# A change to a kernel

A Trainium2 kernel in raw Bass. Each change is traced through the code before it is run; then its result is given, and at the end why.

## The inputs

From the reference program:

~~~python
D_MODEL = 1024
BATCH = 1
SEQ = 256
DEPTH = 2
GRID_W = 64
CTX_LEN = 256
HEAD_DIM = 64
ATTN_HEADS = 8
KV_HEADS = 2
Q_PER_KV = ATTN_HEADS // KV_HEADS
ATTN_WIDTH = ATTN_HEADS * HEAD_DIM
KV_WIDTH = KV_HEADS * HEAD_DIM
WINDOW = 128
BLOCK = 128
FOURIER_GROUPS = 4
FOURIER_GROUP_DIM = 64
FOURIER_WIDTH = FOURIER_GROUPS * FOURIER_GROUP_DIM
CONV_GROUPS = 4
CONV_WIDTH = 256
CONV_TAPS = 3
MIX_WIDTH = ATTN_WIDTH + FOURIER_WIDTH + CONV_WIDTH
PROJ_SIZES = (ATTN_WIDTH, KV_WIDTH, KV_WIDTH, ATTN_WIDTH,
              FOURIER_WIDTH, FOURIER_WIDTH,
              CONV_WIDTH, CONV_WIDTH, CONV_WIDTH, CONV_WIDTH)
PROJ_WIDTH = 2 * ATTN_WIDTH + 2 * KV_WIDTH + 2 * FOURIER_WIDTH + 4 * CONV_WIDTH
ROPE_FREQS = HEAD_DIM // 4
ROPE_BASE = 10000.0
NORM_EPS = 1e-6
N_EVEN = (DEPTH + 1) // 2
N_ODD = DEPTH // 2
N_MOD = 9
D_FF = 2816
EPS = 1e-6
DA_HEADS = 4
DA_HD = 64
DA_VD = 2 * DA_HD
ML_HEADS = 4
ML_QK = 64
ML_V = 128
ML_CONV = 3
GLA_HEADS = 4
GLA_K = 128
CHUNK = 64
def setup_inputs(seed=0):
    out = dict(first_inputs(seed))
    for name, value in second_inputs(seed + 1).items():
        if name != "x":
            out[name + "_2"] = value
    return out
def setup_inputs(seed=0):
    import zlib
    import numpy as np
    out = dict(_drawn_inputs(seed))
    spreads = {}
    factors = {'b_mod': 3.092,
     'sink': 21.561,
     'conv_b': 8.0,
     'mlstm_conv_b_2': 3.831,
     'mlstm_norm_g_2': 3.322}
    for name, (base, spread) in spreads.items():
        noise = np.random.default_rng([zlib.crc32(name.encode()), seed]).standard_normal(out[name].shape)
        drawn = base * np.exp(spread * noise) if base else spread * noise
        out[name] = jnp.asarray(drawn.astype(out[name].dtype))
    for name, factor in factors.items():
        out[name] = (out[name] * factor).astype(out[name].dtype)
    return out
~~~

## The kernel

This version passes the check below. Parts that the changes do not touch are left out, as marked.

~~~python
import math
from contextlib import ExitStack
import numpy as np
import concourse.bass as bass
from concourse import mybir
F32 = mybir.dt.float32
U32 = mybir.dt.uint32
F32R = mybir.dt.float32r
ALU = mybir.AluOpType
ACT = mybir.ActivationFunctionType
AX = mybir.AxisListType
P = 128
D = 1024
KC = D // P
SEQ = 256
CTX = 256
NT = SEQ + CTX
# ... lines 18 to 22 left out
HEADS = 8
# ... lines 24 to 33 left out
LAM_INIT = 0.8 - 0.6 * math.exp(-0.3 * 0)
GLA_TAU = 16.0
# ... lines 36 to 42 stand in the diff
def shape_constants():
    c = {}
# ... lines 45 to 51 left out
        axis, half, f = (p % 64) // 32, (p % 32) // 16, p % 16
# ... lines 53 to 96 left out
        self.kind, self.rises, self.kw, self.start = kind, rises, kw, {}
    def at(self, name, k=0):
        return self.start.get(name, 0) + k
# ... lines 100 to 111 left out
HALF_NORM = {"ms_sum": 1, "rms_ready": 1, "diag_ready": 1, "rstd_ready": 1}
HALF_H = {"t_ready": KC, "hi_ready": KC, "h_ready": KC}
OUT_ORDER = (4, 5, 6, 7, 0, 1, 2, 3)
def plan():
    ph = []
    def add(kind, rises, **kw):
        ph.append(Phase(kind, rises, **kw))
    def gemm(w, col0, n, evac, tok=(0, NT), src="h", ks=(KC,), row0=0, fed=True, peel=False, sumsq=None, hper=0, order=tuple(range(KC)), rises=None, **kw):
        per = 2 if evac == "tok" else len(ks)
        r = gemm_rises(n, per, evac, fed, sumsq)
        for name, count in (rises or {}).items():
            r[name] = r.get(name, 0) + count
        host = None
        if hper:
            host = dict(queue[0])
            segs = hper * (n // 4)
            queue[0]["seg0"] += segs
            if queue[0]["seg0"] == queue[0]["segs"]:
                queue.pop(0)
            assert not queue or queue[0]["seg0"] < queue[0]["segs"]
            r.update({"mod_rows": segs, "mod_cols": segs, "mod_sum0": segs // 2, "mod_sum1": segs // 2, "mod_kept": segs})
        add("gemm", r, hper=hper, host=host, order=order, w=w, col0=col0, n=n, evac=evac, tok=tok, src=src, ks=ks,
            per=per, step=2 if evac == "tok" else 4, row0=row0, fed=fed, peel=peel or not fed, sumsq=sumsq, **kw)
    def squares(nt):
        add("squares", {"sq_ready": KC, "sq_used": KC - 1, "sums_clear": 1}, nt=nt)
    def norm(mode, nt, n=0, **kw):
# ... lines 138 to 157 left out
    for l in range(DEPTH):
        both = l < DEPTH - 1
        nt = NT if both else SEQ
        if l == 0:
            mod(2 * D // SEG)
            feed()
# ... lines 164 to 185 stand in the diff
        na, sets = 8 * tiles, tiles // 2
        add("mix1", {"v_T": 1, "v_sb": 1, "k_swapped": 1, "roped": 1, "gates_done": 1, "scores_ready": na, "negmax_ready": na,
# ... lines 188 to 190 left out
        if both:
            gemm(("w_out", l), 0, 4, "post", tok=(0, nt), dst=0, l=l, sumsq="y", hper=4, order=OUT_ORDER, clear=True, adds=4,
                 rises={"sq_used": 4, "sums_clear": 1})
# ... lines 194 to 203 stand in the diff
        if l:
            modvec(1, l, (0, 1, 2))
        def ffn(i, nt, hpers):
            w = ("ffn_w_in_2", l, i)
            if (l, i) == (0, 0):
                add("head", {"unit_done": 4, "w_hi": 4, "w_ready": 4, "c_done": 2, **{f"bank_free{b}": 1 for b in range(4)}, "ms_sum": 2, "rms_ready": 2,
                             "diag_ready": 2, "rstd_ready": 2, "added": 4, "presq": 4, "pre_added": 2, **HALF_H,
                             "sg_half": 4, "gh_hi": 4, "g_half": 2, "g_ready": 2}, w=w)
            else:
                norm("pre", nt, block=1, l=l, n=2 * i)
            for half in range(2):
                if (l, i, half) == (0, 0, 0):
                    gemm(w, 2 * P, 2 * FH - 4, "swiglu", tok=(0, nt), dst=2, hper=hpers[0])
# ... lines 217 to 219 left out
                gemm(("ffn_w_out_2", l, i), 0, KC, "resid", tok=(0, nt), src="g", ks=(6, 5), row0=half * FH, l=l, g=2 * i,
                     sumsq="resid" if half else None, fed=not (last and i and half), peel=i and half, hper=hpers[2 * half + 1])
# ... lines 222 to 268 left out
def build_program(nc, t, const, out):
    phases, total = plan()
    seen = {}
    with ExitStack() as stack:
# ... lines 273 to 283 left out
        def over(name, base, at, shape, dt=F32):
            return nc.alloc_sbuf_tensor_at(name, shape, dt, offset=base_of[base] + 4 * at)
        resid = over("resid", "resid", 0, [P, KC, NT])
# ... lines 287 to 299 left out
        h_hi = over("h_hi", "hT", 0, [P, KC, NT], F32R)
        h_lo = over("h_lo", "mixT", 0, [P, KC, NT], F32R)
# ... lines 302 to 313 left out
        modT = [sb(f"modT{i}", [P, 24 if i < 2 else 72, 2]) for i in range(4)]
        modA = [sb(f"modA{i}", [P, 2 if i < 2 else 6, KC, 2]) for i in range(4)]
        ps = stack.enter_context(nc.psum_tensor("ps", [P, 8, BANK], F32))
        epsc = sb("epsc", [P, 1])
        work = vtok[:, :, :].rearrange("p a d -> p (a d)")
        sq = work[:, 0:1024].rearrange("p (s n) -> p s n", n=NT)
        sqsum, diag = work[:, 1024:1536], work[:, 1536:2048]
        sg = work[:, 2560:3584].rearrange("p (s n) -> p s n", n=NT)
# ... lines 322 to 327 stand in the diff
        wfbd = over("wfbd", "wfbd", 0, [P, 4, P])
        sinkb = sb("sinkb", [P, DEPTH * HEADS])
        nsink = sb("nsink", [P, DEPTH * HEADS])
        dlam = sb("dlam", [P, 4 * HD])
        small = sb("small", [P, 256])
# ... lines 333 to 337 left out
        def S(name):
            if name not in sems:
                sems[name] = stack.enter_context(nc.semaphore(name))
            return sems[name]
        def up(ins, name, times=1, by=1):
            seen[name] = seen.get(name, 0) + times * by
            return ins.then_inc(S(name), by)
# ... lines 345 to 379 left out
        def turns(eng, n, step, peel=False):
# ... lines 381 to 394 left out
        def hosted(p, j, js):
            k = p.kw
            every = k["step"] // k["hper"] if k["hper"] else 0
            return j // every if every and len(js) == k["step"] and j % every == 0 else None
# ... lines 399 to 409 left out
        def vectors(eng, rows, parts):
            k = 0
            for name, n in parts:
                eng.dma_start(rows[k:k + n, :], t[name]).then_inc(S("rows_in" if rows is rows1 else "consts_in"), 16)
                k += n
        def sp_setup(eng, p):
# ... lines 416 to 420 left out
            first = next(q for q in phases if q.kind == "mod")
# ... lines 422 to 449 left out
        def sp_segment(eng, p, i, per_turn, x):
            m = p.kw["host"] or p.kw
            blk, l = m["block"], m["l"]
            w = (t["w_mod"], t["ada_w_2"])[blk][l].rearrange("(k p) n -> p k n", p=P)
            b = (t["b_mod"], t["ada_b_2"])[blk]
            par = x % 2
            cols = bass.ds((i * per_turn + (m["seg0"] + x)) * SEG, SEG)
            before = p.at(f"mod_sum{par}") + x // 2
            if before or not isinstance(i, int):
                eng.wait_ge(S(f"mod_sum{par}"), i * (per_turn // 2) + before)
            eng.dma_start(modw[:, par], w[:, :, cols]).then_inc(mod_full[par], 16)
            eng.dma_start(modb[0:2, par, :], b[l:l + 1, cols].broadcast_to([2, SEG])).then_inc(mod_full[par], 16)
# ... lines 462 to 467 left out
        def sp_fetch(eng, p):
            eng.wait_ge(S("added"), p.at("added"))
# ... lines 470 to 476 left out
        def sp_four(eng, p, w, cols):
            w3 = w.rearrange("(k p) n -> p k n", p=P)
            for n, col in enumerate(cols):
# ... lines 480 to 483 left out
        def sp_cross(eng, p):
            sp_four(eng, p, weight(("w_out", p.kw["l"])), [(4 + n) * P for n in range(4)])
        def sp_head(eng, p):
            sp_four(eng, p, weight(p.kw["w"]), [(n // 2) * P + (n % 2) * D_FF for n in range(4)])
        def sp_gemm(eng, p):
            k = p.kw
            w, ks, u0, per, step = weight(k["w"]), k["ks"], p.at("unit_done"), k["per"], k["step"]
            w3 = w.rearrange("(k p) n -> p k n", p=P)
            if u0 == first_deep:
# ... lines 493 to 501 stand in the diff
                        if u >= STAGE:
# ... lines 503 to 506 left out
                        elif k["evac"] == "tok":
                            col = i * (4 * P) + (k["col0"] + (2 * j + s) * P)
                        else:
                            col = i * (4 * P) + (k["col0"] + j * P)
# ... lines 511 to 516 stand in the diff
                    eng.wait_ge(S("out_sb"), 2 * tile + half + 1)
                    eng.dma_start(out[tile * P:(tile + 1) * P, half * 512:half * 512 + 512],
# ... lines 519 to 563 left out
        def pe_norm(eng, p):
# ... lines 565 to 568 left out
            eng.wait_ge(S("sq_used"), p.at("sq_used"))
# ... lines 570 to 576 left out
            for v in range(nt // SEQ):
                eng.wait_ge(S("diag_ready"), p.at("diag_ready", v + 1))
# ... lines 579 to 587 left out
        def pe_post_sums(eng, p, v, used, ready, k):
            eng.wait_ge(S("sq_used"), used)
# ... lines 590 to 592 left out
        def pe_pre_sums(eng, p, v):
            eng.wait_ge(S("pre_added"), p.at("pre_added", 2))
            pe_half_sums(v, [presq[:, 0, 0:SEQ], presq[:, 0, SEQ:NT]], True, False)
            eng.wait_ge(S("presq"), p.at("presq", 4))
            up(pe_half_sums(v, [presq[:, 3, 0:SEQ], presq[:, 3, SEQ:NT]], False, True), "ms_sum")
        def pe_half_rstd(eng, p, v, k):
            eng.wait_ge(S("diag_ready"), p.at("diag_ready", k))
            up(mm(rstd_of(v), onesPP, diag[:, v * SEQ:(v + 1) * SEQ], start=True, stop=True), "rstd_ready")
        W_X = (("hi", "hi"), ("hi", "lo"), ("lo", "hi"))
        def pe_cross(eng, p):
            u0 = p.at("unit_done")
            w_part, x_part = {"hi": w_hi, "lo": w_lo}, {"hi": h_hi, "lo": h_lo}
            for half in range(2):
                cols = slice(half * SEQ, (half + 1) * SEQ)
                for k in range(4):
# ... lines 608 to 610 left out
                    for n, c in enumerate(OUT_ORDER):
# ... lines 612 to 614 left out
                        if half and (k, n) == (0, 3):
                            for name in ("mod_sum1", "mod_kept"):
                                eng.wait_ge(S(name), p.at(name))
                            pe_post_sums(eng, p, 0, p.at("sq_used", 3), p.at("sq_ready", 4), 1)
# ... lines 619 to 621 left out
            pe_pre_sums(eng, p, 0)
            pe_half_rstd(eng, p, 0, 2)
            pe_post_sums(eng, p, 1, p.at("sq_used", 6), p.at("sq_ready", 8), 3)
        def pe_head(eng, p):
            u0 = p.at("unit_done")
            w_part, x_part = {"hi": w_hi, "lo": w_lo}, {"hi": h_hi, "lo": h_lo}
            for half in (1, 0):
                cols = slice(half * SEQ, (half + 1) * SEQ)
                for q in range(2):
                    bank = 2 * q + 1 - half
# ... lines 632 to 641 stand in the diff
                                          start=n + j == 0 and wp == xp, stop=n == KC - 1 and wp == "lo", skip_group_check=True)
                        if half and (q, n) == (0, 1):
                            for name in ("mod_sum1", "mod_kept"):
                                eng.wait_ge(S(name), p.at(name))
                            pe_post_sums(eng, p, 0, p.at("sq_used"), p.at("sq_ready"), 1)
# ... lines 647 to 649 left out
                if half:
                    pe_pre_sums(eng, p, 0)
# ... lines 652 to 668 stand in the diff
            a, b = k["tok"]
            ks, u0, per, step, evac = k["ks"], p.at("unit_done"), k["per"], k["step"], k["evac"]
            w_part = {"hi": w_hi, "lo": w_lo}
            x_part = {"hi": h_hi, "lo": h_lo} if k["src"] == "h" else {"hi": g_hi, "lo": g_lo}
            x_ready, x_chunks = ("h_ready", KC) if k["src"] == "h" else ("g_ready", FH)
            def weights(i, u):
                eng.wait_ge(S("w_ready"), i * (step * per) + (u + 1))
            order = k["order"]
            def operand(n):
                eng.wait_ge(S(x_ready), p.at(x_ready) - x_chunks + n + 1)
            def chunk(j, u, c, x, first, final):
                for wp, xp in W_X:
                    last = mm(ps[:, j, 0:b - a], w_part[wp][:, u % RING, c, :], x_part[xp][:, x, a:b],
                              start=first and wp == xp, stop=final and wp == "lo")
# ... lines 683 to 767 left out
        def act_square(eng, p, src, i, j, rounds):
            if p.at("sq_used") + j >= 2:
                eng.wait_ge(S("sq_used"), i * 4 + (p.at("sq_used") + j - 1))
            up(act(sq[:, j % 2, 0:src.shape[-1]], src, ACT.Square), "sq_ready", rounds)
        def act_norm(eng, p):
            nt, mode = p.kw["nt"], p.kw["mode"]
            rms = small[:, 204:204 + nt // P]
            act(small[:, 212:213], epsc[:, :], ACT.Sqrt)
            eng.wait_ge(S("ms_sum"), p.at("ms_sum", 1))
            up(act(rms, ps[:, 5, 0:nt // 2:64], ACT.Sqrt, scale=1.0 / D, bias=epsc[:, :]), "rms_ready")
            if mode == "pre":
                m = 2 * p.kw["block"] + p.kw["l"]
                for c in range(KC):
                    eng.wait_ge(S("t_ready"), p.at("t_ready", c + 1))
                    for v in range(nt // SEQ):
                        sh = modT[m][:, p.kw["n"] * 24 + c, v:v + 1]
# ... lines 784 to 789 stand in the diff
            eng.wait_ge(S("ms_sum"), p.at("ms_sum", k))
            up(act(half_roots(v)[0], half_sums(v)[:, 0:2 * 64:64], ACT.Sqrt, scale=1.0 / D, bias=epsc[:, :]), "rms_ready")
# ... lines 792 to 800 stand in the diff
            l, u0, used = p.kw["l"], p.at("unit_done"), p.at("sq_used")
            def keep(half, k):
                cols = slice(half * SEQ, (half + 1) * SEQ)
                eng.wait_ge(S("unit_done"), u0 + k + 1) if half else eng.wait_ge(S("x_done"), p.at("x_done", k + 1))
                if half == 0:
                    eng.wait_ge(S("sq_used"), used + k - 1)
                elif k >= 2:
                    eng.wait_ge(S("sq_used"), used + k + 2)
                up(act(sq[:, k % 2, cols], ps[:, k, cols], ACT.Square), "sq_ready")
                up(act_post_half(eng, p, l, k, 4 + k, half), f"bank_free{k}")
# ... lines 811 to 817 stand in the diff
                keep(0, k)
            act_half_root(eng, p, 0, 1)
            keep(1, 0)
            act_split(eng, u0 + 4)
# ... lines 822 to 824 left out
            act_split(eng, u0 + 5)
            pair_square(2)
# ... lines 827 to 832 stand in the diff
            for c in range(1, KC):
# ... lines 834 to 842 stand in the diff
            act_half_root(eng, p, 0, 2)
            for c in range(KC):
                act_half_high(eng, p, 0, c, 2, 0)
            eng.wait_ge(S("h_ready"), p.at("h_ready", KC))
            def gate(half, q):
                cols, bank = slice(half * SEQ, (half + 1) * SEQ), 2 * q + 1 - half
                eng.wait_ge(S("c_done"), p.at("c_done", q + 1)) if half else eng.wait_ge(S("unit_done"), u0 + 2 * q + 2)
                up(act(sg[:, q, cols], ps[:, bank, 0:SEQ], ACT.Silu), "sg_half")
            gate(1, 0)
            gate(1, 1)
# ... lines 853 to 875 stand in the diff
            if u >= RING:
                eng.wait_ge(S("unit_done"), i * turn + (u - RING + 1))
            up(act(w_hi[:, u % RING], slot, ACT.Copy), "w_hi", rounds)
        def act_feed(eng, p):
            for s in range(LEAD):
                act_split(eng, p.at("unit_done") + s)
        def act_high(p, c, x, nt, **kw):
            up(act(h_hi[:, c, 0:nt], x, ACT.Copy, **kw), "hi_ready")
        def act_presplit(eng, p):
            if p.kw["l"]:
# ... lines 886 to 888 left out
            if p.kw["l"] == 0:
                eng.wait_ge(S("roped2"), p.at("roped2"))
                eng.wait_ge(S("lam_e"), p.at("lam_e"))
                up(act(small[:, 162:164], small[:, 160:162], ACT.Exp), "lam_ready")
            up(act(parts[0][:, :, :], w[:, :, :], ACT.Copy), "small_hi")
        def act_gemm(eng, p):
            k = p.kw
            a, b = k["tok"]
# ... lines 897 to 944 left out
        V = nc.vector
# ... lines 946 to 949 left out
        def dve_setup(eng, p):
            for z in (svec[:, :, :, :], wfbd[:, :, :], modb[:, :, :], wgate[:, :, :], gateb[:, :], wlr[:, :, :]):
                V.memset(z, 0.0).then_inc(S("zeroed"), 1)
            V.memset(epsc[:, :], EPS).then_inc(S("eps_set"), 1)
# ... lines 954 to 1005 left out
        def dve_norm(eng, p):
            nt, mode = p.kw["nt"], p.kw["mode"]
            eng.wait_ge(S("rms_ready"), p.at("rms_ready", 1))
# ... lines 1009 to 1017 left out
            def scaled(c):
                if c >= 3:
                    eng.wait_ge(S("h_ready"), p.at("h_ready", c - 2))
                for v, cols in enumerate(halves):
                    if c == 0:
                        eng.wait_ge(S("rstd_ready"), p.at("rstd_ready", v + 1))
# ... lines 1024 to 1026 left out
            def low_part(c):
                eng.wait_ge(S("hi_ready"), p.at("hi_ready", c + 1))
# ... lines 1029 to 1039 left out
            for c in range(KC):
                for v, cols in enumerate(halves):
                    if c == 0:
                        eng.wait_ge(S("rstd_ready"), p.at("rstd_ready", v + 1))
                    up(V.scalar_tensor_tensor(hT[:, c, cols], resid[:, c, cols], cols1[:, FINAL_G + c:FINAL_G + c + 1],
                                              rstd_of(v), ALU.mult, ALU.mult), "normed")
            eng.wait_ge(S("normed"), p.at("normed", KC * (nt // SEQ)))
        def dve_half_diag(eng, p, v, k):
            rms, inv = half_roots(v)
            eng.wait_ge(S("rms_ready"), p.at("rms_ready", k))
            link(V.reciprocal(inv, rms))
            up(V.tensor_tensor(diag[:, v * SEQ:(v + 1) * SEQ].rearrange("p (a n) -> p a n", n=P), ident.unsqueeze(1).broadcast_to([P, 2, P]),
                               inv.unsqueeze(2).broadcast_to([P, 2, P]), ALU.mult), "diag_ready")
        def dve_add_pair(eng, p, v, n):
            y, r = (x[:, 2 * n:2 * n + 2, v * SEQ:(v + 1) * SEQ] for x in (big3, resid))
            link(V.tensor_tensor(y, y, rstd_of(v).unsqueeze(1).broadcast_to([P, 2, SEQ]), ALU.mult))
# ... lines 1056 to 1080 stand in the diff
            eng.wait_ge(S("rstd_ready"), p.at("rstd_ready", 1))
            for n in range(4):
                dve_add_pair(eng, p, 0, n)
# ... lines 1084 to 1097 stand in the diff
            for n in range(4):
                dve_add_pair(eng, p, 0, n)
            dve_half_diag(eng, p, 0, 2)
            eng.wait_ge(S("rstd_ready"), p.at("rstd_ready", 2))
            eng.wait_ge(S("added"), p.at("added", 4))
            dve_pre_half(eng, p, 0, 2, 0)
            def gated(half, q):
                cols, bank, n = slice(half * SEQ, (half + 1) * SEQ), 2 * q + 1 - half, 2 * (1 - half) + q + 1
# ... lines 1106 to 1110 left out
                up(V.tensor_tensor(gt[:, cols], sg[:, q, cols], ps[:, bank, SEQ:NT], ALU.mult), f"bank_free{bank}")
                eng.wait_ge(S(f"bank_free{bank}"), p.at(f"bank_free{bank}", 1))
                up(V.tensor_copy(g_hi[:, q, cols], gt[:, cols]), "gh_hi")
                eng.wait_ge(S("gh_hi"), p.at("gh_hi", n))
                up(V.tensor_tensor(g_lo[:, q, cols], gt[:, cols], g_hi[:, q, cols].bitcast(F32), ALU.subtract), "g_half" if half else "g_ready")
            gated(1, 0)
            gated(1, 1)
# ... lines 1118 to 1123 stand in the diff
            if what == "post_c":
# ... lines 1125 to 1148 stand in the diff
            up(V.tensor_tensor(w_lo[:, u % RING], arrival(u)[0], w_hi[:, u % RING].bitcast(F32), ALU.subtract), "w_ready", rounds)
        def dve_feed(eng, p):
            for s in range(LEAD):
                dve_split(eng, p.at("unit_done") + s)
        def dve_low(eng, p, n, c, nt):
            eng.wait_ge(S("hi_ready"), p.at("hi_ready", n + 1))
            up(V.tensor_tensor(h_lo[:, c, 0:nt], mixT[:, c, 0:nt], h_hi[:, c, 0:nt].bitcast(F32), ALU.subtract), "h_ready")
        def dve_presplit(eng, p):
# ... lines 1157 to 1159 left out
        def dve_gemm(eng, p):
            k = p.kw
            a, b = k["tok"]
# ... lines 1163 to 1165 left out
            def evacuate(i, j, rounds):
                if evac == "post" or evac in ("copy", "swiglu") and (j % 2) != (evac == "swiglu"):
                    return
                eng.wait_ge(S("unit_done"), i * turn + (u0 + j * per + per))
                if evac == "swiglu":
# ... lines 1171 to 1173 left out
                    cols = bass.ds(i * (2 * NT) + (k["dst"] + j // 2) * NT, n)
# ... lines 1175 to 1179 left out
                elif evac == "resid":
                    gate = modA[2 + k["l"]][:, :, :, :].rearrange("p s c v -> p (s c v)")
                    for v in range(n // SEQ):
                        cols = bass.ds(i * (4 * NT) + j * NT + v * SEQ, SEQ)
# ... lines 1184 to 1209 left out
        def pool_sums(eng, p, n, items, step):
            if p.at("ms_sum"):
                eng.wait_ge(S("ms_sum"), p.at("ms_sum"))
            up(nc.gpsimd.memset(sqsum[:, :], 0.0), "sums_clear")
            eng.wait_ge(S("sums_clear"), p.at("sums_clear", 1))
            for i, js, rounds in turns(eng, items - 1, step):
                for j in js:
                    eng.wait_ge(S("sq_ready"), i * step + (p.at("sq_ready") + j + 1))
                    if p.at("sq_used") + j:
                        eng.wait_ge(S("sq_used"), i * step + (p.at("sq_used") + j))
                    up(nc.gpsimd.tensor_tensor(sqsum[:, 0:n], sqsum[:, 0:n], sq[:, j % 2, 0:n], ALU.add), "sq_used", rounds)
# ... lines 1221 to 1223 left out
        def pool_add_square(eng, p, cols, slot, ready, used):
            eng.wait_ge(S("sq_ready"), ready)
            if used:
                eng.wait_ge(S("sq_used"), used)
            up(nc.gpsimd.tensor_tensor(sqsum[:, cols], sqsum[:, cols], sq[:, slot, cols], ALU.add), "sq_used")
        def pool_pairs(eng, p):
            for n in (1, 2):
                eng.wait_ge(S("presq"), p.at("presq", n + 1))
                if n == 2:
                    eng.wait_ge(S("pre_added"), p.at("pre_added", 1))
                up(nc.gpsimd.tensor_tensor(presq[:, 0, :], presq[:, 0, :], presq[:, n, :], ALU.add), "pre_added")
# ... lines 1235 to 1244 left out
        def pool_gemm(eng, p):
            k = p.kw
            if k["evac"] == "post":
                n = k["tok"][1] - k["tok"][0]
                if k["clear"]:
                    eng.wait_ge(S("unit_done"), p.at("unit_done", 1))
                    eng.wait_ge(S("ms_sum"), p.at("ms_sum"))
                    up(nc.gpsimd.memset(sqsum[:, :], 0.0), "sums_clear")
                    eng.wait_ge(S("sums_clear"), p.at("sums_clear", 1))
# ... lines 1254 to 1273 left out
        def conv3(x, y, taps, w, bias, sets, done=None):
# ... lines 1275 to 1292 left out
        def pe_mix1(eng, p):
# ... lines 1294 to 1325 left out
            def scores(m):
                for n in (2 * m, 2 * m + 1):
                    t_, h, k0, kt = items[n]
# ... lines 1329 to 1341 left out
            def values(n):
                t_, h, k0, kt = items[n]
                g = h // Q_PER_KV
                eng.wait_ge(S("probsT_sb"), p.at("probsT_sb", n + 1))
                if h == 0:
                    if t_ < 2:
                        eng.wait_ge(S("dft3_gated"), p.at("dft3_gated", 2))
                    else:
                        eng.wait_ge(S("att_kept"), p.at("att_kept", t_ - 1))
# ... lines 1351 to 1367 left out
            eng.wait_ge(S("att_kept"), p.at("att_kept", N // HEADS))
# ... lines 1369 to 1377 left out
        def act_mix1(eng, p):
# ... lines 1379 to 1395 left out
            def exps(n):
# ... lines 1397 to 1402 left out
                t_, h = items[n][0:2]
                if h == HEADS - 1:
                    eng.wait_ge(S("sink_args"), p.at("sink_args", t_ + 1))
                    e = esink[:, HEADS * t_:HEADS * t_ + HEADS]
# ... lines 1407 to 1413 left out
            for n in range(len(items)):
                exps(n)
                if n:
                    keep_T(n - 1)
                if n == HEADS - 1:
                    eng.wait_ge(S("dft3_gated"), p.at("dft3_gated", 2))
                    act_feed(eng, p)
                if n == HEADS + 3:
                    eng.wait_ge(S("conv_done"), p.at("conv_done", 1))
                    for c in range(4, KC):
                        act_high(p, c, mixT[:, c, 0:nt], nt)
            keep_T(len(items) - 1)
# ... lines 1426 to 1436 left out
        def dve_mix1(eng, p):
# ... lines 1438 to 1445 left out
            def gate_fourier():
                eng.wait_ge(S("gates_done"), p.at("gates_done"))
# ... lines 1448 to 1450 left out
            def maxima(n):
                t_, h, k0, kt = items[n]
# ... lines 1453 to 1460 left out
                if h == HEADS - 1:
                    heads = slice(n + 1 - HEADS, n + 1)
                    eng.wait_ge(S("negmax_ready"), p.at("negmax_ready", n + 1))
                    up(V.tensor_tensor(esink[:, heads], nm[:, heads], sinkb[:, l * HEADS:(l + 1) * HEADS], ALU.add), "sink_args")
            def keep(t_):
                heads = slice(t_ * HEADS, (t_ + 1) * HEADS)
                eng.wait_ge(S("sink_exp"), p.at("sink_exp", t_ + 1))
                link(V.tensor_tensor(rsum[:, heads], rsum[:, heads], esink[:, heads], ALU.add))
                link(V.reciprocal(rsum[:, heads], rsum[:, heads]))
                eng.wait_ge(S("pv_done"), p.at("pv_done", HEADS * (t_ + 1)))
                up(V.tensor_tensor(atok1[:, t_, :].rearrange("p (h e) -> p h e", e=HD), ps[:, 6 + t_ % 2, :].rearrange("p (h e) -> p h e", e=HD),
                                   rsum[:, heads].unsqueeze(2).broadcast_to([P, HEADS, HD]), ALU.mult), "att_kept")
            for n in range(len(items)):
                if n == 2:
                    gate_fourier()
                maxima(n)
                if n == HEADS + 2:
                    dve_feed(eng, p)
                if n == HEADS + 5:
                    for c in range(4, KC):
                        dve_low(eng, p, c - 4, c, nt)
                if n >= HEADS and n % HEADS == 4:
                    keep(n // HEADS - 1)
            keep(len(items) // HEADS - 1)
# ... lines 1485 to 1490 left out
        def pool_mix1(eng, p):
# ... lines 1492 to 1501 left out
            eng.wait_ge(S("gates_done"), p.at("gates_done", 1))
# ... lines 1503 to 1532 left out
        def pe_even(eng, p):
# ... lines 1534 to 1633 left out
            eng.wait_ge(S("h_ready"), p.at("h_ready", 2))
# ... lines 1635 to 1639 left out
        def act_even(eng, p):
# ... lines 1641 to 1688 left out
            for j in range(8):
# ... lines 1690 to 1696 left out
                for a in range(2):
                    act(decay[:, j % 2, a, 0, :], dargs[:, j % 2, a, 0, :], ACT.Exp, bias=a_of(a))
                    act(decay[:, j % 2, a, 1, :], ps[:, 3 + j % 2, 0:SEQ], ACT.Exp, bias=a_of(2 + a), scale=-1.0)
                    last = act(decay[:, j % 2, a, 2, :], dargs[:, j % 2, a, 1, :], ACT.Exp, bias=a_of(2 + a))
                up(last, "decay")
                if j == 1:
                    act_feed(eng, p)
                if j in (3, 5, 7):
                    square_mem((j - 3) // 2)
            eng.wait_ge(S("att_sq"), p.at("att_sq", N2))
            roots(0)
            square_mem(3)
# ... lines 1709 to 1711 left out
            for h in range(DA_HEADS):
                act_high(p, h, ps[:, h, :], NT, scale=small[:, 165:166])
# ... lines 1714 to 1745 left out
        def dve_even(eng, p):
# ... lines 1747 to 1797 left out
            def memory(j):
# ... lines 1799 to 1811 left out
                else:
                    eng.wait_ge(S("mem_done"), p.at("mem_done", j))
                    for t_ in range(TT):
                        m = mtok[:, t_, h, :]
                        last = V.scalar_tensor_tensor(m, nd[:, t_ // 2, t_ % 2, 0:P], dcol[:, t_:t_ + 1], m, ALU.mult, ALU.add)
                    up(last, "mem_done")
            eng.wait_ge(S("consts_in"), 16 * (CONST_LOADS + 1))
            args(0)
            args(1)
            for j in range(8):
                weighted(j)
                if j == 2:
                    dve_feed(eng, p)
                if j + 2 < 8:
                    args(j + 2)
                if j:
                    memory(j - 1)
            eng.wait_ge(S("roots"), p.at("roots", 1))
# ... lines 1830 to 1838 left out
            for h in range(DA_HEADS):
                eng.wait_ge(S("hi_ready"), p.at("hi_ready", h + 1))
                up(V.scalar_tensor_tensor(h_lo[:, h, :], ps[:, h, :], small[:, 165:166], h_hi[:, h, :].bitcast(F32), ALU.mult, ALU.subtract), "h_ready")
# ... lines 1842 to 2113 left out
~~~

## The check

Each version is built for the chip and then run in the instruction-level simulator with its race detector on. The run must end, and the outputs must be finite and agree with the reference within bounds. A version can fail by a data race, a semaphore race, a deadlock, NaN or inf, wrong values, a read of memory that it has not written, or a refusal by the build. The simulator fills memory that was never written with NaN and refuses most reads of bytes that still belong to an earlier tile.

## Change 1, to the kernel above

~~~diff
--- before.py
+++ after.py
@@ -36,7 +36,7 @@
 STAGE = 2
 RING = 4
 DEEP = 4
-LEAD = 2
+LEAD = 3
 FH = FC // 2
 SEG = 256
 NEG = -1.0e30
@@ -164,22 +164,25 @@
             modvec(0, l, (0,))
             add("constants", {"rows_T": 1, "rows_sb": 1})
             norm("pre", NT, block=0, l=l, n=0)
-            gemm(("w_in", l), 0, 4, "copy", dst=0)
-            gemm(("w_in", l), 512, 4, "copy", dst=4, hper=4)
+            gemm(("w_in", l), 0, 4, "copy", dst=0, hper=2)
+            gemm(("w_in", l), 512, 4, "copy", dst=4, hper=2)
             gemm(("w_in", l), 1024, 6, "copy", dst=8, hper=4)
             add("gates", {"gates_done": 1}, nt=nt)
-            gemm(("w_in", l), 1792, 8, "copy", dst=14, fed=False, hper=2)
+            gemm(("w_in", l), 1792, 8, "copy", dst=14, fed=False, hper=4)
             modvec(0, 0, (1,))
             modvec(0, 1, (0,))
         else:
             gemm(("w_in", l), 0, 4, "copy", tok=(0, nt), dst=0, extra="post_c",
-                 rises={"rstd_ready": 1, "added": 4, "presq": 4, "pre_added": 2})
-            gemm(("w_in", l), 768, 4, "copy", tok=(0, nt), dst=6, hper=2, extra="sum_c", rises=HALF_NORM)
+                 rises={"rstd_ready": 1, "added": 4, "presq": 3, "pre_added": 2})
+            gemm(("w_in", l), 768, 4, "copy", tok=(0, nt), dst=6, hper=2, extra="sum_c", rises={"presq": 1, "ms_sum": 1, "rms_ready": 1, "diag_ready": 1})
             add("fetch", {})
-            gemm(("w_in", l), 1280, 4, "copy", tok=(0, nt), dst=10, hper=2, extra="pre_c", rises=HALF_H, norm=(1, 0))
+            gemm(("w_in", l), 1280, 4, "copy", tok=(0, nt), dst=10, hper=2, extra="pre_c", norm=(1, 0), first=0, done=(0, 0, 0),
+                 rises={"rstd_ready": 1, "t_ready": 8, "hi_ready": 6, "h_ready": 4})
+            add("gates", {"gates_done": 1}, nt=nt)
+            gemm(("w_in", l), 1792, 4, "copy", tok=(0, nt), dst=14, extra="pre_c", norm=(1, 0), first=4, done=(8, 6, 4),
+                 rises={"hi_ready": 2, "h_ready": 4})
             gemm(("w_in", l), 512, 2, "copy", dst=4)
-            add("gates", {"gates_done": 1}, nt=nt)
-            gemm(("w_in", l), 1792, 8, "copy", tok=(0, nt), dst=14, fed=False, hper=2)
+            gemm(("w_in", l), 2304, 4, "copy", tok=(0, nt), dst=18, fed=False)
             modvec(0, 1, (1,))
             modvec(1, 0, (0,), (0,))
         tiles = TT if both else 2
@@ -194,10 +197,10 @@
             add("cross", {"unit_done": 4, "w_hi": 4, "w_ready": 4, "x_done": 4, **{f"bank_free{b}": 2 for b in range(4)}, "sq_ready": 8, "sq_used": 6,
                           "ms_sum": 3, "rms_ready": 3, "diag_ready": 3, "rstd_ready": 2, "added": 4, "presq": 4, "pre_added": 2, **HALF_H}, l=l)
         else:
-            gemm(("w_out", l), 0, 4, "post", tok=(0, nt), dst=0, l=l, sumsq="y", hper=2, order=OUT_ORDER, clear=True, adds=4, extra="sum_ctx2",
-                 rises={"sq_used": 4, "sums_clear": 1, "ms_sum": 1, "rms_ready": 1, "diag_ready": 1, "presq": 4, "pre_added": 2})
+            gemm(("w_out", l), 0, 4, "post", tok=(0, nt), dst=0, l=l, sumsq="y", hper=2, order=OUT_ORDER, clear=True, adds=4, extra="sum_ctx2", norm=(2, 0), first=-3, done=(0, 0, 0),
+                 rises={"sq_used": 4, "sums_clear": 1, "ms_sum": 1, "rms_ready": 1, "diag_ready": 1, "rstd_ready": 1, "presq": 4, "pre_added": 2, "t_ready": 2})
             gemm(("w_out", l), 512, 4, "post", tok=(0, nt), dst=4, l=l, sumsq="y", order=OUT_ORDER, clear=False, adds=3, extra="pre_ctx2", norm=(2, 0),
-                 rises={"sq_used": 3, "rstd_ready": 1, **HALF_H})
+                 first=1, done=(2, 0, 0), rises={"sq_used": 3, "t_ready": 6, "hi_ready": 8, "h_ready": 8})
             add("mask", {})
     for l in range(DEPTH):
         last = l == DEPTH - 1
@@ -322,6 +325,7 @@
         gt = work[:, 3584:4096]
         tnorm = work[:, 2560:4096].rearrange("p (s n) -> p s n", n=NT)
         presq = work[:, 2048:4096].rearrange("p (s n) -> p s n", n=NT)
+        tn = work[:, 2560:4096].rearrange("p (s n) -> p s n", n=SEQ)
         def rstd_of(v):
             return ps[:, 6 + v, 0:SEQ]
         ones = sb("ones", [P, SEQ])
@@ -493,9 +497,6 @@
                 eng.wait_ge(S("mod_rows"), total["mod_rows"])
             for i, js, _ in turns(eng, k["n"], step):
                 for j in js:
-                    x = hosted(p, j, js)
-                    if x is not None:
-                        sp_segment(eng, p, i, k["hper"], x)
                     for s in range(per):
                         u = u0 + j * per + s
                         slot, full, _, again = arrival(u)
@@ -511,6 +512,9 @@
                             first = k["row0"] + sum(ks[:s])
                             rows = slice(first, first + ks[s])
                         eng.dma_start(slot[:, 0:rows.stop - rows.start, :], w3[:, rows, bass.ds(col, P)]).then_inc(full, 16)
+                    x = hosted(p, j, js)
+                    if x is not None:
+                        sp_segment(eng, p, i, k["hper"], x)
         def sp_store(eng, p):
             for tile in range(2):
                 for half in range(2):
@@ -632,10 +636,9 @@
                     eng.wait_ge(S(f"bank_free{bank}"), p.at(f"bank_free{bank}"))
                     if half:
                         eng.wait_ge(S("w_ready"), u0 + 2 * q + 2)
-                        eng.wait_ge(S("h_ready"), p.at("h_ready"))
                     for n in range(KC):
-                        if half == 0 and q == 0:
-                            eng.wait_ge(S("h_ready"), p.at("h_ready", n + 1))
+                        if q == 0:
+                            eng.wait_ge(S("h_ready"), p.at("h_ready", n + 1 - KC * half))
                         for j in range(2):
                             for wp, xp in W_X:
                                 last = mm(ps[:, bank, j * SEQ:(j + 1) * SEQ], w_part[wp][:, (u0 + 2 * q + j) % RING, n, :], x_part[xp][:, n, cols],
@@ -652,17 +655,17 @@
                     pe_half_rstd(eng, p, 0, 2)
         def pe_extra(eng, p, j):
             what = p.kw["extra"]
-            if what in ("post_c", "pre_ctx2") and j == 0:
+            if what == "post_c" and j == 0 or what == "pre_c" and j == 0 and p.kw["first"] == 0:
                 eng.wait_ge(S("diag_ready"), p.at("diag_ready"))
                 up(mm(rstd_of(1), onesPP, diag[:, SEQ:NT], start=True, stop=True), "rstd_ready")
-            if what == "sum_c" and j == 0:
+            if what == "sum_c" and j == 2:
                 eng.wait_ge(S("pre_added"), p.at("pre_added"))
                 pe_half_sums(1, [presq[:, 0, 0:SEQ], presq[:, 0, SEQ:NT]], True, False)
-                eng.wait_ge(S("presq"), p.at("presq"))
+                eng.wait_ge(S("presq"), p.at("presq", 1))
                 up(pe_half_sums(1, [presq[:, 3, 0:SEQ], presq[:, 3, SEQ:NT]], False, True), "ms_sum")
+            if what == "sum_ctx2" and j == 1:
+                pe_pre_sums(eng, p, 1)
             if what == "sum_ctx2" and j == 2:
-                pe_pre_sums(eng, p, 1)
-            if what == "sum_c" and j == 2:
                 pe_half_rstd(eng, p, 1, 1)
         def pe_gemm(eng, p):
             k = p.kw
@@ -784,6 +787,8 @@
                         cols = slice(v * SEQ, (v + 1) * SEQ)
                         last = act(h_hi[:, c, cols], tnorm[:, c % 3, cols], ACT.Identity, bias=sh, scale=1.0)
                     up(last, "hi_ready")
+        def chain_done(p):
+            return p.kw.get("done", (0, 0, 0))
         def half_roots(v):
             return small[:, 204 + 2 * v:206 + 2 * v], small[:, 208 + 2 * v:210 + 2 * v]
         def act_half_root(eng, p, v, k):
@@ -792,9 +797,9 @@
         def act_pair_square(eng, p, v, n):
             up(act(presq[:, n, :].rearrange("p (c k) -> p c k", c=2), resid[:, 2 * n:2 * n + 2, v * SEQ:(v + 1) * SEQ], ACT.Square), "presq")
         def act_half_high(eng, p, v, c, m, n):
-            eng.wait_ge(S("t_ready"), p.at("t_ready", c + 1))
+            eng.wait_ge(S("t_ready"), p.at("t_ready", c + 1 - chain_done(p)[0]))
             cols = slice(v * SEQ, (v + 1) * SEQ)
-            up(act(h_hi[:, c, cols], tnorm[:, c % 3, cols], ACT.Identity, bias=modT[m][:, n * 24 + c, v:v + 1], scale=1.0), "hi_ready")
+            up(act(h_hi[:, c, cols], tn[:, c % 6, :], ACT.Identity, bias=modT[m][:, n * 24 + c, v:v + 1], scale=1.0), "hi_ready")
         def act_post_half(eng, p, l, bank, c, v):
             return act(big3[:, c, v * SEQ:(v + 1) * SEQ], ps[:, bank, v * SEQ:(v + 1) * SEQ], ACT.Copy, scale=modA[l][:, 1, c, v:v + 1])
         def act_cross(eng, p):
@@ -811,7 +816,6 @@
             def pair_square(n):
                 eng.wait_ge(S("added"), p.at("added", n + 1))
                 act_pair_square(eng, p, 0, n)
-            act_split(eng, u0 + 2)
             act_split(eng, u0 + 3)
             act(small[:, 212:213], epsc[:, :], ACT.Sqrt)
             for k in range(4):
@@ -827,6 +831,7 @@
             pair_square(3)
             keep(1, 2)
             act_half_root(eng, p, 0, 2)
+            act_split(eng, u0 + 6)
             keep(1, 3)
             act_half_high(eng, p, 0, 0, l + 1, 0)
             act_half_root(eng, p, 1, 3)
@@ -834,9 +839,8 @@
                 act_half_high(eng, p, 0, c, l + 1, 0)
         def act_head(eng, p):
             u0 = p.at("unit_done")
-            act_split(eng, u0 + 2)
+            act_split(eng, u0 + 3)
             act_half_root(eng, p, 0, 1)
-            act_split(eng, u0 + 3)
             for n in range(4):
                 eng.wait_ge(S("added"), p.at("added", n + 1))
                 act_pair_square(eng, p, 0, n)
@@ -853,23 +857,27 @@
             act_split(eng, u0 + 4)
             act_split(eng, u0 + 5)
             gate(0, 0)
+            act_split(eng, u0 + 6)
             gate(0, 1)
         def act_extra(eng, p, j):
             what = p.kw["extra"]
-            if what == "post_c":
-                eng.wait_ge(S("added"), p.at("added", j + 1))
-                act_pair_square(eng, p, 1, j)
-            if what == "sum_ctx2":
-                if j == 0:
-                    act(small[:, 212:213], epsc[:, :], ACT.Sqrt)
-                if j < 2:
-                    act_pair_square(eng, p, 1, 2 * j)
-                    act_pair_square(eng, p, 1, 2 * j + 1)
-            if what == "sum_c" and j == 1 or what == "sum_ctx2" and j == 3:
+            if what == "post_c" and j:
+                eng.wait_ge(S("added"), p.at("added", j))
+                act_pair_square(eng, p, 1, j - 1)
+            if what == "sum_c" and j == 0:
+                eng.wait_ge(S("added"), p.at("added"))
+                act_pair_square(eng, p, 1, 3)
+            if what == "sum_ctx2" and j == 0:
+                act(small[:, 212:213], epsc[:, :], ACT.Sqrt)
+                for n in range(4):
+                    act_pair_square(eng, p, 1, n)
+            if what == "sum_c" and j == 2 or what == "sum_ctx2" and j == 1:
                 act_half_root(eng, p, 1, 1)
-            if what in ("pre_c", "pre_ctx2"):
-                for c in (2 * j, 2 * j + 1):
+            if "first" in p.kw:
+                for c in chunks_of(p.kw["first"] + j - 1):
                     act_half_high(eng, p, 1, c, *p.kw["norm"])
+        def chunks_of(t_):
+            return (2 * t_, 2 * t_ + 1) if 0 <= t_ < KC // 2 else ()
         def act_split(eng, u, i=0, turn=0, rounds=1):
             slot, full, arrived, _ = arrival(u, i, turn)
             eng.wait_ge(full, arrived)
@@ -1056,25 +1064,24 @@
             up(V.tensor_tensor(r, r, y, ALU.add), "added")
         def dve_half_scaled(eng, p, v, c, m, n):
             cols = slice(v * SEQ, (v + 1) * SEQ)
-            up(V.scalar_tensor_tensor(tnorm[:, c % 3, cols], resid[:, c, cols], modA[m][:, 2 * n, c, v:v + 1], rstd_of(v), ALU.mult, ALU.mult), "t_ready")
+            up(V.scalar_tensor_tensor(tn[:, c % 6, :], resid[:, c, cols], modA[m][:, 2 * n, c, v:v + 1], rstd_of(v), ALU.mult, ALU.mult), "t_ready")
         def dve_half_low(eng, p, v, c, m, n):
             cols = slice(v * SEQ, (v + 1) * SEQ)
-            eng.wait_ge(S("hi_ready"), p.at("hi_ready", c + 1))
-            up(V.scalar_tensor_tensor(h_lo[:, c, cols], tnorm[:, c % 3, cols], modT[m][:, n * 24 + c, v:v + 1], h_hi[:, c, cols].bitcast(F32),
+            eng.wait_ge(S("hi_ready"), p.at("hi_ready", c + 1 - chain_done(p)[1]))
+            up(V.scalar_tensor_tensor(h_lo[:, c, cols], tn[:, c % 6, :], modT[m][:, n * 24 + c, v:v + 1], h_hi[:, c, cols].bitcast(F32),
                                       ALU.add, ALU.subtract), "h_ready")
         def dve_pre_half(eng, p, v, m, n, after_first=None):
             dve_half_scaled(eng, p, v, 0, m, n)
             for c in range(KC):
                 if c + 1 < KC:
-                    if c >= 2:
-                        eng.wait_ge(S("h_ready"), p.at("h_ready", c - 1))
+                    if c >= 5:
+                        eng.wait_ge(S("h_ready"), p.at("h_ready", c - 4))
                     dve_half_scaled(eng, p, v, c + 1, m, n)
                 dve_half_low(eng, p, v, c, m, n)
                 if c == 0 and after_first:
                     after_first()
         def dve_cross(eng, p):
             l, u0 = p.kw["l"], p.at("unit_done")
-            dve_split(eng, u0 + 2)
             dve_split(eng, u0 + 3)
             dve_half_diag(eng, p, 0, 1)
             eng.wait_ge(S("bank_free3"), p.at("bank_free3", 1))
@@ -1084,14 +1091,14 @@
             dve_split(eng, u0 + 4)
             dve_split(eng, u0 + 5)
             dve_half_diag(eng, p, 0, 2)
+            dve_split(eng, u0 + 6)
             eng.wait_ge(S("rstd_ready"), p.at("rstd_ready", 2))
             eng.wait_ge(S("added"), p.at("added", 4))
             dve_pre_half(eng, p, 0, l + 1, 0, after_first=lambda: dve_half_diag(eng, p, 1, 3))
         def dve_head(eng, p):
             u0 = p.at("unit_done")
-            dve_split(eng, u0 + 2)
+            dve_split(eng, u0 + 3)
             dve_half_diag(eng, p, 0, 1)
-            dve_split(eng, u0 + 3)
             for b in range(4):
                 eng.wait_ge(S(f"bank_free{b}"), p.at(f"bank_free{b}"))
             eng.wait_ge(S("rstd_ready"), p.at("rstd_ready", 1))
@@ -1118,6 +1125,7 @@
             dve_split(eng, u0 + 4)
             dve_split(eng, u0 + 5)
             gated(0, 0)
+            dve_split(eng, u0 + 6)
             gated(0, 1)
         def dve_extra(eng, p, j):
             what = p.kw["extra"]
@@ -1125,24 +1133,24 @@
                 if j == 0:
                     eng.wait_ge(S("rstd_ready"), p.at("rstd_ready", 1))
                 dve_add_pair(eng, p, 1, j)
-            if what == "sum_c" and j == 1 or what == "sum_ctx2" and j == 3:
+            if what == "sum_c" and j == 2 or what == "sum_ctx2" and j == 1:
                 dve_half_diag(eng, p, 1, 1)
-            if what in ("pre_c", "pre_ctx2"):
-                if j == 0:
-                    eng.wait_ge(S("rstd_ready"), p.at("rstd_ready", 1 if what == "pre_ctx2" else 0))
+            if "first" in p.kw:
+                t_ = p.kw["first"] + j
+                for c in chunks_of(t_ - 2):
+                    dve_half_low(eng, p, 1, c, *p.kw["norm"])
+                if t_ == 0:
+                    eng.wait_ge(S("rstd_ready"), p.at("rstd_ready", 1))
                     if what == "pre_c":
                         eng.wait_ge(S("added"), p.at("added"))
                     else:
                         eng.wait_ge(S("ctx2_sb"), p.at("ctx2_sb"))
-                for c in (2 * j - 2, 2 * j - 1):
-                    if j:
-                        dve_half_low(eng, p, 1, c, *p.kw["norm"])
-                for c in (2 * j, 2 * j + 1):
-                    if c >= 3:
-                        eng.wait_ge(S("h_ready"), p.at("h_ready", c - 2))
+                for c in chunks_of(t_):
+                    if c >= 6:
+                        eng.wait_ge(S("h_ready"), p.at("h_ready", c - 5 - chain_done(p)[2]))
                     dve_half_scaled(eng, p, 1, c, *p.kw["norm"])
-                for c in (6, 7):
-                    if j == 3:
+                if what == "pre_ctx2" and j == 3:
+                    for c in chunks_of(t_ - 1):
                         dve_half_low(eng, p, 1, c, *p.kw["norm"])
         def dve_split(eng, u, i=0, turn=0, rounds=1):
             eng.wait_ge(S("w_hi"), i * turn + (u + 1))
~~~

### Trace

1. Hunks in order.
- `LEAD` goes from 2 to 3, so weight units are split three ahead in the four-slot ring.
- The plan regroups `hper`, moves `gates`, splits the 8-unit 1792 gemm of l=1 in two, and spreads the v=1 chain over phases with `first` and `done`.
- The w_out gemms of l=1 take `first=-3` and `first=1`.
- `tn` is new: `work[2560:4096]` as six slots of 256.
- `sp_gemm` issues a segment after the loads of its j.
- `pe_head` waits h_ready by chunk for half 1 as well.
- The extras of PE, ACT and DVE move, and cross and head swap the split of u0+2 for one of u0+6.

2. Host segments. The l=0 w_in calls gave 4+4+4=12 and now give 2+2+4+8=16. The l=1 calls gave 2+2+4=8 and now give 2+2=4. The sum is 20 both ways. If the first queue entry holds the rest of a 12-segment vector after the 8 of `mod(2*D//SEG)`, then 8+2+2 pops it. Next 4+8 pops block 0, l=1, before `modvec(0, 1, (0,))`. Block 1 then gets 4 (w_out, l=0) and 4 by `modvec(1, 0, (0,), (0,))`, that is 8 segments of 256, which is shift and scale. No pop boundary is passed over, so the assert holds.

3. SP order with LEAD 3. Can a split of unit j+3 wait on a segment that the same step must consume? With hper=4, load j+3 now follows segment j+2, which waits for the sum of segment j. Before, load j+2 followed segment j+2, with the same wait for segment j. The step that splits is therefore held by the same segment as before, so the SP move offsets the longer lead.

4. Ring. `act_split` for u waits `unit_done` at u-RING+1. At step u it splits u+3 and needs u units done, that is unit u-1, which PE finishes without this split. Three fed units leave one slot. The peeled turn of a `fed=False` gemm has at least four units, which covers a lead of three. At `first_deep`, SP waits for total `mod_rows`, and the split that meets this wait is one unit earlier than before. The phase concerned and its `hpers` are left out, so this stays open.

5. Cross. Units u0..u0+2 come from the previous gemm and u0+3 is split first. `act_split(u0+6)` waits unit_done u0+3, which `keep(1, 2)` has already waited for. PE reaches it in half 1 before `pe_pre_sums`. SP's load of u0+6 needs a staging slot, freed by the split of u0+4 earlier in both queues. DVE puts its part after `dve_half_diag(0, 2)` and waits w_hi from ACT, which does not wait on DVE there. There is no cycle.

6. Head. The split of u0+6 needs unit_done u0+3, from half 0, q=1. That matmul needs bank 3 and h_ready, both given earlier. For this split ACT waits for SP's load and for PE; DVE's split follows `gated(0, 0)`. For half 1, the per-chunk wait is p.at-8+n+1. The last eight rises before head are the eight of pre_ctx2, in chunk order, so chunk n is ready.

7. tn in `dve_pre_half`. The write of chunk c+1 reuses the slot of chunk c-5, whose low part gives h_ready c-4. At c=5, chunk 6 enters slot 0 after h_ready 1; at c=6, chunk 7 enters slot 1 after h_ready 2. The low part waited hi_ready, so ACT has read the slot too. Size: 6*256=1536 floats, exactly 2560:4096. The operands stay SBUF, with one PSUM input (`rstd_of`).

8. tn over presq slots 1 to 3. The first scaled write follows rstd_ready, which follows diag, rms and ms_sum, hence PE's reads of presq 0 and 3. `pre_added` ended the Pool reads. In the other direction, the v=1 squares of post_c and sum_c wait `added`, which DVE raises after the v=0 low parts.

9. Chain in l=1, first pre_c (t_=0..3). Scaled runs on chunks 0..7, so t_ready 8. High runs at j=1..3 on 0..5, so 6. Low runs at j=2,3 on 0..3, so 4. At j=3 chunk 6 waits h_ready 1, given at j=2. Second phase (first=4): high 6,7 at j=0 waits t at c+1-8 over a base that holds the 8. Low 4,5 at j=0 and 6,7 at j=1 wait hi with -6. The rises are 2 and 4. All agree.

10. Chain in w_out. first=-3 gives t_=0 only at j=3: scaled 0,1, t_ready 2. Then first=1: scaled 2..7 at j=0..2, high 0..7 at j=0..3, low 0,1 / 2,3 / 4,5 then 6,7. Rises 6, 8, 8 agree. Chunk 6 at j=2 waits h_ready 1, given at j=1.

11. Operand waits. `operand(n)` waits p.at-8+n+1. In the 1792 gemm the top value includes only the four low parts of the phase before, so PE does not wait on its own phase. The full-token 512 gemm comes after both halves and waits all eight.

12. Moved sums. In post_c, ACT squares pairs 0..2 at j=1..3 after `added` j; pair 3 follows in sum_c at j=0. The counts 3+1 match `p.at("presq", 1)`. Pool's `presq` waits reach 3, met within post_c. PE sums at j=2, the ACT root and the DVE diag at j=2, and rstd at j=0 of pre_c with `p.at("diag_ready")`. PE's unit 2 was split ahead, so ACT's wait for ms_sum closes no cycle.

13. sum_ctx2. All four squares are at ACT j=0, PE sums at j=1, root and diag at j=1, rstd at j=2, and DVE's rstd wait at j=3. Does Pool make its pairs early enough? `pe_pre_sums` waits pre_added 2 before units 2 and 3 can issue. If the pairs stood behind the square of unit 2, PE would stall for ever. The Pool lines that place them are left out. The old wait at j=2 shows only that they did not stand behind unit 3. This is the tightest new wait.

14. `gates` now runs before the v=1 chain ends. It has nt=256. DVE's scaled 6,7 at j=3 may still read bank 7 when ACT enters gates. Whether gates touches a PSUM bank is left out, so a collision is possible only if it touches bank 7. The half sums against the mod banks are likewise unseen; sums at j=2 beside hper=2 occurred in the earlier sum_ctx2.

15. Weighing. Every printed count, slot and wait agrees, and the SP reorder answers the new lead. The remaining risks lie in unseen lines: Pool's pairs at sum_ctx2 and the first_deep wait (deadlock), and the gates bank (race). The riskiest printed access is chunk 6 into tn slot 0, closed by `p.at("h_ready", c - 5 - chain_done(p)[2])`. The forecast is a pass, with deadlock the likeliest alternative.

Verdict before the run: it passes the check (chance of passing: 75 in 100).

### Result

The version deadlocked.

~~~text
DeadlockException: Deadlock detected!
simulate(): machine quiescent with 10 timeline(s) still parked — deadlock:
  Core 0: ACT waits for SP, SP waits for DVE, DVE waits for ACT.
  The program has branches, so an instruction said to be still to come may never run.
  Core 0: ACT is stuck at I-12991 (EventSemaphore, just before kernel.py:886): w_full0 (Sem240) is 1296 and must be >= 1312. SP I-1196 (DMACopy, kernel.py:514) adds 16 on each pass of its loop, and SP is stuck in that loop at I-18771; 15 more instructions would add to it.
  Core 0: SP is stuck at I-18771 (FusedRegOps, just before kernel.py:514): w_ready (Sem121) is 160 and must be >= 161. DVE I-16472 (TensorTensor, kernel.py:1157) would add 1, but comes 5 instructions after I-16466, where DVE is stuck; 131 more instructions would add to it.
  Core 0: DVE is stuck at I-16466 (EventSemaphore, just before kernel.py:1802): decay (Sem186) is 2 and must be >= 3. ACT I-13000 (Activation, kernel.py:1708) would add 1, but comes 8 instructions after I-12991, where ACT is stuck; 5 more instructions would add to it.
  Core 0: PE is stuck at I-7396 (Matmult, kernel.py:1592): decay (Sem186) is 2 and must be >= 3. ACT I-13000 (Activation, kernel.py:1708) would add 1, but comes 8 instructions after I-12991, where ACT is stuck; 5 more instructions would add to it.
  Core 0: PL is stuck at I-320 (TensorTensor, kernel.py:1867): rstds (Sem192) is 0 and must be >= 1. DVE I-16584 (Reciprocal, kernel.py:1838) would add 1, but comes 81 instructions after I-16466
~~~

## Trying a fix

The message shows a ring of three. ACT, in `act_even`, waits for `w_full0` 1312 and has 1296. SP waits for `w_ready` 161 and has 160. DVE waits for `decay` 3 and has 2. With `STAGE` 2, the third fed unit reuses the first one's staging slot, so its load needs DVE's split of that first unit. `act_feed` runs at j == 1, but `dve_feed` comes after `weighted(2)`, whose `decay` ACT raises only after its feed. `LEAD` 2 fitted the two slots; `LEAD = 3` sets the fault off. DVE's feed must come before its wait for `decay` 3. At j == 1 everything in front of it has already run. Printed `mix1` has its feeds apart too, but likely was passed before this stop, so it stays.

~~~diff
--- before.py
+++ after.py
@@ -1829,5 +1829,5 @@
             for j in range(8):
                 weighted(j)
-                if j == 2:
+                if j == 1:
                     dve_feed(eng, p)
                 if j + 2 < 8:
~~~

ACT raises `decay` 2 before its feed, so DVE leaves `weighted(1)`, splits the first unit and frees its staging slot; SP loads the third unit and both feeds end. Counts are unchanged. DVE writes `w_lo` earlier, which matters only if unseen lines alias it. The larger risks were hidden by this stop: the left-out feeds of the odd layer, and the wait for total `mod_rows` at `first_deep`, now met one unit earlier. A pass is somewhat likelier than not. Chance of passing: 64 in 100.

The patched version passed the check.

The patched version passed, which confirms the ring at the feed in `even`; it was not run on a chip. This is a cure: DVE frees the slot before its next `decay` wait. It gives up the later place of DVE's splits, which now precede `args(3)`. "DVE's feed must come before its wait for `decay` 3" is too strong: ACT could feed after raising it. That `mix1` had been passed was a guess resting on left-out lines of `plan`.

## Why change 1 failed

One uninterrupted feed may not exceed the staging slots if their release needs a later instruction of the same engine. The rule comes from the code: `sp_gemm` refills a slot under `if u >= STAGE:`, and `dve_split` is its last reader. Before the change, `LEAD` equalled `STAGE`, so no fed unit waited for a slot that the same feed had to free.

A chip would hang too (not run): the Trainium skill's page on debugging hangs lists unsatisfiable semaphore waits as a cause, and its PSUM page makes the ScalarE and VectorE queues strict FIFO.

The trace in hindsight. Step 4 went wrong. "Three fed units leave one slot" counts only the four-slot `RING` against `unit_done`. It assumed that staging could hold a third unit, although step 5 names a staging slot for the cross unit. No step visited the callers of `act_feed` and `dve_feed`.

The printed code pointed to it: `STAGE = 2`, `if u >= STAGE:` in `sp_gemm`, `arrival(u)[0]` read by `dve_split`, and the two feeds on opposite sides of one `decay` count in `act_even` and `dve_even`. The wait under `if u >= STAGE:` and the `decay` wait inside `weighted` stand in left-out lines; the message supplies both, as `w_ready` 161 and `decay` 3.

Step 3 likewise weighed the longer lead only against segments. Step 15 was therefore wrong to say that every printed slot and wait agrees, and wrong to place the remaining risks in unseen lines. Step 13 was wrong to call Pool's pairs the tightest new wait: the third unit's load was the wait that could not be met. The doubts about Pool's pairs, the `first_deep` wait and the gates bank concern lines that the patched version keeps, so no such fault appears there in the simulator; the chip is not settled by that.

To carry over. When a prefetch lead grows, count every buffer on the path, staging as well as ring, at each place where the units are fed in one run. If the lead exceeds the staging slots, check that the engine freeing a slot needs nothing issued after the feed on the engine that waits.
